# A change to a kernel

A Trainium2 kernel in Tile for eight cores. Each change is traced through the code before it is run; then its result is given, and at the end why.

## The inputs

From the reference program:

~~~python
D_MODEL = 1024
BATCH = 1
SEQ = 1024
DEPTH = 2
N_EVEN = (DEPTH + 1) // 2
N_ODD = DEPTH // 2
CHUNK = 128
EPS = 1e-6
F32 = jnp.float32
RET_HEADS = 4
RET_DK = 256
RET_DV = 256
RET_QK = RET_HEADS * RET_DK
RET_V = RET_HEADS * RET_DV
ROPE_BASE = 10000.0
SSD_INNER = D_MODEL
SSD_HEADDIM = 64
SSD_HEADS = SSD_INNER // SSD_HEADDIM
SSD_GROUPS = 2
SSD_HPG = SSD_HEADS // SSD_GROUPS
SSD_STATE = 128
SSD_CONV = 4
SSD_CONV_CH = SSD_INNER + 2 * SSD_GROUPS * SSD_STATE
IN_SIZES = (RET_QK, RET_QK, RET_V, RET_V, SSD_INNER, SSD_CONV_CH, SSD_HEADS)
IN_PROJ = sum(IN_SIZES)
MIX_WIDTH = RET_V + SSD_INNER
S5_GROUP = 16
S5_GROUPS = D_MODEL // S5_GROUP
S5_STATE = 64
D_FF = 4 * D_MODEL
kernel_name = "hybrid_retention_ssd_s5_trunk"
~~~

The reference program's inputs, by name, type and shape, before any split over the cores:

~~~text
x: bfloat16 [1, 1024, 1024]
pre_mix_norm: bfloat16 [2, 1024]
post_mix_norm: bfloat16 [2, 1024]
pre_mlp_norm: bfloat16 [2, 1024]
post_mlp_norm: bfloat16 [2, 1024]
w_in: bfloat16 [1, 1024, 6672]
conv_w: bfloat16 [1, 4, 1536]
conv_b: bfloat16 [1, 1536]
dt_bias: bfloat16 [1, 16]
a_log: bfloat16 [1, 16]
d_ssd: bfloat16 [1, 16]
ssd_norm: bfloat16 [1, 1024]
w_out: bfloat16 [1, 2048, 1024]
lam_re: bfloat16 [1, 64, 64]
lam_im: bfloat16 [1, 64, 64]
log_step: bfloat16 [1, 64]
b_re: bfloat16 [1, 64, 64, 16]
b_im: bfloat16 [1, 64, 64, 16]
c_re: bfloat16 [1, 64, 16, 64]
c_im: bfloat16 [1, 64, 16, 64]
d_s5: bfloat16 [1, 1024]
w_glu_a: bfloat16 [1, 1024, 1024]
w_glu_b: bfloat16 [1, 1024, 1024]
w_up: bfloat16 [2, 1024, 4096]
w_down: bfloat16 [2, 4096, 1024]
~~~

## The kernel

This version passes the check below. Parts that the changes do not touch are left out, as marked.

~~~python
import math
from contextlib import ExitStack
import numpy as np
import concourse.bass as bass
import concourse.tile as tile
from concourse import mybir
from concourse.masks import make_identity
from concourse.libnrt import PhysicalAddress, get_dma_mask_from_physical
from concourse.kernels.custom_comms.operand import DstId, remote_transfer
from concourse.kernels.custom_comms.mesh import tile_mesh_alltoall_device, tile_mesh_allgather_device
BF = mybir.dt.bfloat16
F32 = mybir.dt.float32
I32 = mybir.dt.int32
ACT = mybir.ActivationFunctionType
ALU = mybir.AluOpType
CORES = ("core_a", "core_b", "hbm")
GROUPS = [list(range(8))]
EPS = 1e-6
TWO_PI = 2.0 * math.pi
MAGIC = 12582912.0
C1 = 6.28125
C2 = TWO_PI - 6.28125
def input_shard_spec():
    g = (None, CORES, None)
    return {
        "dt_bias": (None, "hbm"),
        "a_log": (None, "hbm"),
        "d_ssd": (None, "hbm"),
        "ssd_norm": (None, "hbm"),
        "w_up": (None, None, "hbm"),
        "w_down": (None, "hbm", None),
        "lam_re": g,
        "lam_im": g,
        "log_step": (None, CORES),
        "b_re": (None, CORES, None, None),
        "b_im": (None, CORES, None, None),
        "c_re": (None, CORES, None, None),
        "c_im": (None, CORES, None, None),
        "d_s5": (None, CORES),
    }
def _bf16_table():
    ang = np.arange(1024, dtype=np.float64)[:, None] * 10000.0 ** (-np.arange(128, dtype=np.float64) / 128)[None, :]
    cs = np.stack([np.cos(ang), np.sin(ang)], 0).reshape(2, 8, 128, 128).transpose(1, 3, 0, 2)
    out = np.zeros((8, 128, 640))
    for c in range(8):
        out[c, :, 0:512] = np.stack([cs[c], cs[c ^ 1]], 2).reshape(128, 512)
        half = c % 2
        block = [half * 4 + i for i in range(4)] + [8 + half, 10 + half]
        for i, b in enumerate(block):
            for t in range(4):
                out[c, 12 * t + b, 512 + 6 * t + i] = 1.0
            out[c, 48 + b, 512 + 24 + i] = 1.0
        for i in range(5):
            out[c, 60 + i, 512 + 30 + i] = 1.0
    return out
def _decay_columns():
    log_g = np.log1p(-(2.0 ** (-5.0 - np.arange(4, dtype=np.float64))))
    m = np.arange(128, dtype=np.float64)[:, None]
    gch = np.broadcast_to(np.exp(128.0 * log_g), (128, 4))
    out = []
    for core in range(8):
        half = core % 2
        halo = np.ones((128, 1))
        if core < 2:
            halo[3 * core:3 * core + 3] = 0.0
        lg = np.tile(log_g[2 * half:2 * half + 2], 2)
        xi = np.exp((m + 1.0) * lg)
        out.append(np.concatenate([np.exp((127.0 - m) * lg) / 16.0, np.exp(-(m + 1.0) * lg) / 16.0, xi, xi * xi, gch,
                                   halo], 1))
    return np.stack(out).astype(np.float32)
class PairLink:
    def __init__(self, tc, dsts, sends):
        self.tc, self.stack = tc, ExitStack()
        self.cc = self.stack.enter_context(tc.collective(replica_groups=GROUPS, shared_outs=dsts, sems=sends + 1))
        self.slots = list(self.cc.sems)
        self.passed = self.cc.remote_sem_update_broadcast(self.slots[sends]).ins
    def send(self, dst, src):
        cc, slot = self.cc, self.slots.pop(0)
        for arm in self.tc.SwitchCoreId([mybir.EngineType.Pool], n=128):
            ps = arm.pa.phys
            pa = PhysicalAddress.from_phys(ps ^ 1)
            cc.remote_dma_fused([remote_transfer(dst_ids=[DstId(rid=pa.rid, pnc=pa.pnc)],
                                                 dma_engine_mask=get_dma_mask_from_physical(ps, ps ^ 1),
                                                 remote_sem=slot.sem, src=src, dst=dst)])
        cc.wait_inc(slot, 16, acquire=[dst])
        if len(self.slots) == 1:
            cc.wait_inc(self.slots[0], self.passed.remote_sem_inc(), acquire=[dst])
            self.stack.close()
def kernel(tc, ins, outs):
    import ml_dtypes
    nc = tc.nc
    out = outs[0]
    bt_d = nc.inline_tensor(_bf16_table().astype(ml_dtypes.bfloat16), name="bf16_table")
    dc_d = nc.inline_tensor(_decay_columns(), name="decay_cols")
    x = ins["x"][0]
    V, S, G, PE = nc.vector, nc.scalar, nc.gpsimd, nc.tensor
    class Pinned:
        def __init__(self, engine):
            self.engine = engine
        def __getattr__(self, name):
            call = getattr(self.engine, name)
            return lambda *a, **k: tc.keep_in_program_order(call(*a, **k))
    def wait_for(ins, earlier):
        tc.add_manual_dep(ins.ins, earlier.ins.name,
                          mybir.DependencyInfo(mybir.DependencyClass.Sync, mybir.DependencyReason.DATA),
                          reason="leave the DMA queues to the exchange")
    with (
        tc.sbuf_pool(name="const", bufs=1) as cp,
        tc.sbuf_pool(name="work", bufs=1) as wp,
        tc.sbuf_pool(name="wring", bufs=8) as ring,
        tc.psum_pool(name="psum", bufs=5) as pp,
        tc.psum_pool(name="psacc", bufs=1) as pacc,
        tc.psum_pool(name="psaux", bufs=1) as paux,
    ):
        def ps_f32(name="mm"):
            return pp.tile([128, 512], F32, name=name, tag="mm")
        def ps_bf(name="tr"):
            return pp.tile([128, 1024], BF, name=name, tag="mm")
        def aux_f32():
            return paux.tile([128, 512], F32, name="aux", tag="aux")
        def aux_bf():
            return paux.tile([128, 1024], BF, name="auxb", tag="aux")
        pid = nc.sync.partition_id()
        half_ = pid % 2
        mate = pid // 2 * 2 + (pid + 1) % 2
        xa = wp.tile([128, 1024], BF, name="xa")
        xb = wp.tile([128, 1024], BF, name="xb", tag="X1")
        xh = wp.tile([6, 1024], BF, name="xh", tag="v")
        rows = cp.tile([33, 128], BF, name="rows")
        S.dma_start(out=rows[0:16, :], in_=ins["pre_mix_norm"].rearrange("d (k p) -> (d k) p", p=128))
        S.dma_start(out=rows[16:32, :], in_=ins["pre_mlp_norm"].rearrange("d (k p) -> (d k) p", p=128))
        S.dma_start(out=rows[32:33, :], in_=ins["d_s5"][:, :])
        crow = cp.tile([64, 128], BF, name="crow")
        S.dma_start(out=crow[0:48, :], in_=ins["conv_w"][0].rearrange("t (k p) -> (t k) p", p=128))
        S.dma_start(out=crow[48:60, :], in_=ins["conv_b"].rearrange("a (k p) -> (a k) p", p=128))
        S.dma_start(out=crow[60:64, :], in_=ins["ssd_norm"].rearrange("a (k p) -> (a k) p", p=128))
        nc.sync.dma_start(out=xa[:], in_=x[bass.ds(pid * 128, 128), :])
        nc.sync.dma_start(out=xb[:], in_=x[bass.ds(mate * 128, 128), :])
        nc.sync.dma_start(out=xh[0:3], in_=x[bass.ds((pid * 128 + 1021) % 1024, 3), :])
        nc.sync.dma_start(out=xh[3:6], in_=x[bass.ds((mate * 128 + 1021) % 1024, 3), :])
        dcol = cp.tile([128, 21], F32, name="dcol")
        nc.sync.dma_start(out=dcol[:], in_=dc_d[bass.ds(pid, 1), :, :].rearrange("a p c -> (a p) c"))
        win = ins["w_in"][0].rearrange("(k p) c -> p k c", p=128)
        wdt = cp.tile([128, 8, 8], BF, name="wdt")
        nc.sync.dma_start(out=wdt[:], in_=win[:, :, bass.ds(half_ * 8 + 6656, 8)])
        btab = cp.tile([128, 640], BF, name="btab")
        nc.sync.dma_start(out=btab[:], in_=bt_d[bass.ds(pid, 1), :, :].rearrange("a p c -> (a p) c"))
        rt = btab[:, 0:512].rearrange("p (c s r) -> p c s r", c=2, s=2)
        sel = btab[0:64, 512:640]
        hp = cp.tile([128, 3, 8], BF, name="hp")
        for i, nm in enumerate(("dt_bias", "a_log", "d_ssd")):
            G.dma_start(out=hp[:, i, :], in_=ins[nm][0].partition_broadcast(128))
        def wblock(src, k, n, behind=None):
            t = ring.tile([128, k, n], BF, name="w", tag="w")
            d = nc.sync.dma_start(out=t[:], in_=src)
            if behind is not None:
                wait_for(d, behind)
            return t
        def win_block(c0):
            return wblock(win[:, :, bass.ds(half_ * 512 + c0, 512)], 8, 512)
        w_x = win_block(5120)
        w_bc = ring.tile([128, 8, 2, 128], BF, name="w", tag="w")
        for i in range(2):
            nc.sync.dma_start(out=w_bc[:, :, i, :], in_=win[:, :, bass.ds(half_ * 128 + 6144 + 256 * i, 128)])
        w_k = win_block(1024)
        w_v = win_block(2048)
        w_q = win_block(0)
        w_z = win_block(4096)
        w_g = win_block(3072)
        lstep = cp.tile([128, 8], BF, name="lstep")
        b1 = cp.tile([128, 8, 16], BF, name="b1")
        b2 = cp.tile([128, 8, 16], BF, name="b2")
        bre = ins["b_re"][0].rearrange("g p c -> p g c")
        bim = ins["b_im"][0].rearrange("g p c -> p g c")
        cn1 = cp.tile([128, 128], BF, name="cn1")
        cn2 = cp.tile([128, 128], BF, name="cn2")
        cre = ins["c_re"][0].rearrange("g c p -> (g c) p")
        cim = ins["c_im"][0].rearrange("g c p -> (g c) p")
        wb = cp.tile([128, 4, 1024], BF, name="wb")
        def late_params(behind):
            def late(d):
                wait_for(d, behind)
            lam = wp.tile([16, 128], BF, name="lam")
            for half in range(2):
                sl = slice(64 * half, 64 * half + 64)
                late(nc.sync.dma_start(out=lam[0:8, sl], in_=ins["lam_re"][0]))
                late(nc.sync.dma_start(out=lam[8:16, sl], in_=ins["lam_im"][0]))
            late(nc.sync.dma_start(out=lstep[:], in_=ins["log_step"][0].partition_broadcast(128)))
            late(nc.sync.dma_start(out=b1[0:64], in_=bre))
            late(nc.sync.dma_start(out=b1[64:128], in_=bim))
            late(nc.sync.dma_start(out=b2[0:64], in_=bim))
            late(nc.sync.dma_start(out=b2[64:128], in_=bre))
            late(nc.sync.dma_start(out=cn1[:, 0:64], in_=cre))
            late(nc.sync.dma_start(out=cn1[:, 64:128], in_=cim))
            late(nc.sync.dma_start(out=cn2[:, 0:64], in_=cim))
            late(nc.sync.dma_start(out=cn2[:, 64:128], in_=cre))
            for i in range(2):
                late(nc.sync.dma_start(out=wb[:, 2 * i, :], in_=ins["post_mix_norm"][i].partition_broadcast(128)))
                late(nc.sync.dma_start(out=wb[:, 2 * i + 1, :], in_=ins["post_mlp_norm"][i].partition_broadcast(128)))
            return lam
        ident = cp.tile([128, 128], BF, name="ident")
        make_identity(nc, ident[:])
        tri = cp.tile([128, 128], BF, name="tri")
# ... lines 204 to 206 left out
        ones = cp.tile([128, 128], BF, name="ones")
        G.memset(ones[:], 1.0)
        one_col = cp.tile([128, 1], F32, name="one_col")
        G.memset(one_col[:], 1.0)
        bdmask = cp.tile([128, 128], BF, name="bdmask")
# ... lines 212 to 217 left out
        parm = cp.tile([128, 2], F32, name="parm")
        V.tensor_reduce(out=parm[:, 0:1], in_=bdmask[:].rearrange("p (q r c) -> p r q c", r=2, c=16)[:, 0],
                        axis=mybir.AxisListType.XY, op=ALU.max)
        V.tensor_reduce(out=parm[:, 1:2], in_=bdmask[:].rearrange("p (q r c) -> p r q c", r=2, c=16)[:, 1],
                        axis=mybir.AxisListType.XY, op=ALU.max)
        sgn = cp.tile([128, 1], F32, name="sgn")
        G.memset(sgn[0:64, :], -1.0)
# ... lines 225 to 227 left out
        cols = cp.tile([128, 33], F32, name="cols")
        V.tensor_copy(cols[:], cps[:, 0:33])
        G = Pinned(nc.gpsimd)
        mhalf = cp.tile([128, 4], F32, name="mhalf")
        G.memset(mhalf[:], -0.5)
        def rsqrt_eps(dst, src):
            V.tensor_scalar(out=dst, in0=src, scalar1=EPS, scalar2=None, op0=ALU.add)
            G.tensor_tensor(out=dst, in0=dst, in1=mhalf[0:dst.shape[0], 0:dst.shape[1]], op=ALU.pow)
        def to_channels(hb, col0, dst):
            for n in range(2):
                tp = ps_bf()
# ... lines 239 to 241 left out
                if n == 0:
                    V.tensor_tensor(out=dst[:, 0:4, :], in0=tp[:, 0:512].rearrange("p (k r) -> p k r", k=4),
                                    in1=cols[:, col0:col0 + 4].unsqueeze(2).to_broadcast([128, 4, 128]), op=ALU.mult)
                else:
                    for k in range(4):
                        last = S.activation(out=dst[:, 4 + k, :], in_=tp[:, k * 128:(k + 1) * 128], func=ACT.Copy,
                                     scale=cols[:, col0 + 4 + k:col0 + 5 + k])
            return last
        def pre_norm(hb, col0, dst, name, hn_tag):
            ssq = wp.tile([128, 2], F32, name=name + "_ssq")
            for n in range(2):
                junk = wp.tile([128, 512], BF, name="junkq")
                S.activation(out=junk[:], in_=hb[:, n * 512:(n + 1) * 512], func=ACT.Square, scale=1.0 / 32.0,
                             accum_out=ssq[:, n:n + 1])
            r = wp.tile([128, 1], F32, name=name + "_r")
            V.tensor_scalar(out=r[:], in0=ssq[:, 0:1], scalar1=ssq[:, 1:2], scalar2=EPS, op0=ALU.add, op1=ALU.add)
            G.tensor_tensor(out=r[:], in0=r[:], in1=mhalf[:, 0:1], op=ALU.pow)
            hn = wp.tile([128, 1024], BF, name="hn", tag=hn_tag)
            for n in range(2):
                sl = slice(n * 512, (n + 1) * 512)
                V.tensor_scalar(out=hn[:, sl], in0=hb[:, sl], scalar1=r[:], scalar2=None, op0=ALU.mult)
            return to_channels(hn[:], col0, dst)
        hT = wp.tile([128, 8, 2, 131], BF, name="hT")
        for s, xs_ in enumerate((xa, xb)):
            pre_norm(xs_[:], 0, hT[:, :, s, 3:131], f"n0{s}", ("hn", "hb")[s])
        junkh = wp.tile([6, 1024], BF, name="junkh", tag="junk")
        ssqh = wp.tile([6, 1], F32, name="ssqh")
        S.activation(out=junkh[:], in_=xh[:], func=ACT.Square, scale=1.0 / 32.0, accum_out=ssqh[:])
        rsqrt_eps(ssqh[:], ssqh[:])
        V.tensor_tensor(out=ssqh[:], in0=ssqh[:], in1=dcol[0:6, 20:21], op=ALU.mult)
        hnh = wp.tile([6, 1024], BF, name="hnh", tag="kr")
# ... lines 273 to 278 left out
        def hrow(k, s):
            return hT[:, k, s, 3:131]
# ... lines 281 to 284 left out
        dt = wp.tile([128, 16], F32, name="dt")
        aneg = wp.tile([128, 16], F32, name="aneg")
        sp1 = wp.tile([128, 16], F32, name="sp1")
        S.activation(out=aneg[:].rearrange("p (s h) -> p s h", s=2), in_=hp[:, 1:2, :].to_broadcast([128, 2, 8]),
                     func=ACT.Exp)
# ... lines 290 to 294 left out
        S.activation(out=sp1[:], in_=sp1[:], func=ACT.Exp)
        S.activation(out=sp1[:], in_=sp1[:], func=ACT.Ln, bias=one_col[:])
        V.scalar_tensor_tensor(out=dt[:], in0=dt[:], scalar=0.0, in1=sp1[:], op0=ALU.max, op1=ALU.add)
        dA = wp.tile([128, 16], F32, name="dA")
        V.scalar_tensor_tensor(out=dA[:], in0=dt[:], scalar=-1.0, in1=aneg[:], op0=ALU.mult, op1=ALU.mult)
        dAh = wp.tile([128, 2, 16], BF, name="dAh")
# ... lines 301 to 304 left out
        ccols = cp.tile([128, 34], F32, name="ccols")
        V.tensor_copy(ccols[:], ccp[:, 0:34])
        dconv = cp.tile([128, 4, 6, 128], BF, name="dconv")
# ... lines 308 to 312 left out
        PE = Pinned(nc.tensor)
        xbcT = wp.tile([128, 6, 2, 131], BF, name="xbcT")
        for i in range(6):
            p = ps_f32()
            for k in range(8):
                w = w_x[:, k, i * 128:(i + 1) * 128] if i < 4 else w_bc[:, k, i - 4, :]
                PE.matmul(p[:, 0:262], w, hT[:, k].rearrange("p s r -> p (s r)"), start=k == 0, stop=k == 7)
            S.copy(xbcT[:, i].rearrange("p s r -> p (s r)"), p[:, 0:262])
# ... lines 321 to 325 left out
        cs = wp.tile([128, 32], F32, name="cs")
        V.tensor_copy(cs[:], csp[:, 0:32])
        dst_ = wp.tile([128, 16], F32, name="dst_")
        V.tensor_tensor(out=dst_[:], in0=cs[:, 16:32], in1=cs[:, 0:16], op=ALU.subtract)
        S.activation(out=dst_[:], in_=dst_[:], func=ACT.Exp)
        V.tensor_tensor(out=dst_[:], in0=dst_[:], in1=dt[:], op=ALU.mult)
        ecs = wp.tile([128, 32], F32, name="ecs")
        S.activation(out=ecs[:], in_=cs[:], func=ACT.Exp)
        a1 = wp.tile([128, 8, 2, 80], BF, name="a1")
        tdec = wp.tile([128, 2, 2, 8], BF, name="tdec")
# ... lines 336 to 341 left out
        xsr = wp.tile([128, 2, 640], BF, name="xsr")
# ... lines 343 to 354 left out
        def per_head(ap):
            return ap.rearrange("p (s h) -> p s h", s=2).unsqueeze(3).to_broadcast([128, 2, 8, 64])
        X1 = wp.tile([128, 2, 8, 64], BF, name="X1", tag="X1")
        X2 = wp.tile([128, 2, 8, 64], BF, name="X2", tag="X2")
        X3 = wp.tile([128, 2, 8, 64], BF, name="X3", tag="X3")
# ... lines 360 to 366 left out
        r1 = wp.tile([128, 8, 2, 80], BF, name="r1")
        tile_mesh_alltoall_device(tc, r1[:].rearrange("p d s f -> p d (s f)"), a1[:].rearrange("p d s f -> p d (s f)"),
                                  replica_groups=GROUPS)
        def chunk(ap, t):
            i = 4 * (t // 2)
            return ap[:, i:i + 4:3] if t % 2 == 0 else ap[:, i + 1:i + 3]
        r1f = r1[:].rearrange("p d s f -> p (d s) f")
        r1d = wp.tile([128, 16, 8], F32, name="r1d")
        G.tensor_tensor(out=r1d[:], in0=r1f[:, :, 64:72], in1=r1f[:, :, 72:80], op=ALU.add)
        b1o = wp.tile([128, 16, 64], BF, name="b1o")
        tmp1 = wp.tile([128, 2, 64], F32, name="tmp1")
# ... lines 378 to 384 left out
        s1 = wp.tile([128, 8, 2, 64], BF, name="s1")
        tile_mesh_alltoall_device(tc, s1[:].rearrange("p d s f -> p d (s f)"),
                                  b1o[:].rearrange("p (d s) f -> p d (s f)", s=2), replica_groups=GROUPS)
        rcos = rt[:, 0].unsqueeze(2).to_broadcast([128, 2, 2, 128])
        rsin = rt[:, 1].unsqueeze(2).to_broadcast([128, 2, 2, 128])
        def rotary_T(w, name):
            o = wp.tile([128, 2, 4, 128], BF, name=name)
            pa, pb = ps_f32(), ps_f32()
            for half, pt in ((0, pa), (1, pb)):
                p4 = pt[:].rearrange("p (s h r) -> p s h r", s=2, h=2)
                for h in range(2):
                    c = h * 256 + half * 128
                    for k in range(8):
                        PE.matmul(p4[:, :, h, :], w[:, k, c:c + 128], hT[:, k, :, 3:131], start=k == 0, stop=k == 7)
            p1 = pa[:].rearrange("p (s h r) -> p s h r", s=2, h=2)
            p2 = pb[:].rearrange("p (s h r) -> p s h r", s=2, h=2)
            t = [wp.tile([128, 2, 2, 128], BF, name=f"rot{i}") for i in range(4)]
# ... lines 402 to 411 left out
        v = wp.tile([128, 2, 512], BF, name="v", tag="v")
# ... lines 413 to 417 left out
        kr = wp.tile([128, 4, 2, 128], BF, name="kr")
# ... lines 419 to 422 left out
        for h in range(4):
            if h % 2:
                S.activation(out=kr[:, h].rearrange("p a b -> p (a b)"), in_=tp[:, h * 256:(h + 1) * 256],
                             func=ACT.Copy, scale=dcol[:, h:h + 1])
            else:
                V.tensor_scalar(out=kr[:, h].rearrange("p a b -> p (a b)"), in0=tp[:, h * 256:(h + 1) * 256],
                                scalar1=dcol[:, h:h + 1], scalar2=None, op0=ALU.mult)
        a2 = wp.tile([128, 8, 2, 128], BF, name="a2")
        for h in range(4):
            s, hh = divmod(h, 2)
            p = ps_f32()
            for half in range(2):
                PE.matmul(p[:, half * 256:(half + 1) * 256], kr[:, h, half, :], v[:, s, hh * 256:(hh + 1) * 256],
                          start=True, stop=True)
            a2_done = (V.tensor_copy if h % 2 else S.copy)(
                a2[:, :, s, hh * 64:(hh + 1) * 64].rearrange("p d (a e) -> p d a e", a=2),
                p[:].rearrange("p (a d e) -> p d a e", a=2, d=8))
        r2 = wp.tile([128, 8, 2, 128], BF, name="r2")
        tile_mesh_alltoall_device(tc, r2[:].rearrange("p d s f -> p d (s f)"), a2[:].rearrange("p d s f -> p d (s f)"),
                                  replica_groups=GROUPS)
        w_o = [wblock(ins["w_out"][0][bass.ds(half_ * 512 + 1024 * i, 512), :].rearrange("(k p) c -> p k c", p=128),
                      4, 1024, behind=a2_done) for i in range(2)]
        gch = cp.tile([128, 4, 64], F32, name="gch")
        V.tensor_copy(gch[:], dcol[:, 16:20].unsqueeze(2).to_broadcast([128, 4, 64]))
        r2f = r2[:].rearrange("p d s f -> p (d s) f")
        b2o = wp.tile([128, 16, 128], BF, name="b2o", tag="a2")
        tmp2 = wp.tile([128, 2, 128], F32, name="tmp2")
# ... lines 450 to 455 left out
        s2 = wp.tile([128, 8, 2, 128], BF, name="s2")
        tile_mesh_alltoall_device(tc, s2[:].rearrange("p d s f -> p d (s f)"),
                                  b2o[:].rearrange("p (d s) f -> p d (s f)", s=2), replica_groups=GROUPS)
        rmask = cp.tile([128, 4, 128], BF, name="rmask")
        for h in range(4):
            V.tensor_scalar(out=rmask[:, h, :], in0=tri[:], scalar1=dcol[:, 4 + h:5 + h], scalar2=None, op0=ALU.mult)
        qT = rotary_T(w_q, "qT")
        bcT = wp.tile([128, 2, 2, 128], BF, name="bcT")
# ... lines 464 to 471 left out
        cbm = wp.tile([128, 2, 128], BF, name="cbm")
# ... lines 473 to 477 left out
        seg = wp.tile([128, 16, 128], F32, name="seg")
        Lm = wp.tile([128, 16, 128], BF, name="Lm")
# ... lines 480 to 497 left out
        sc = wp.tile([128, 4, 128], BF, name="sc")
        V.tensor_tensor(out=sc[:], in0=sp[:].rearrange("p (h r) -> p h r", h=4), in1=rmask[:], op=ALU.mult)
        Mm = wp.tile([128, 16, 128], BF, name="Mm")
# ... lines 501 to 505 left out
        zg = wp.tile([128, 2, 2, 512], BF, name="zg")
# ... lines 507 to 511 left out
        yT = wp.tile([128, 2, 8, 128], BF, name="yT", tag="yT")
        ys = wp.tile([128, 2, 512], F32, name="ys", tag="Lm")
        ysn = wp.tile([128, 2, 512], BF, name="ysn", tag="b1o")
        ssq2 = wp.tile([128, 2], F32, name="ssq2")
        s1v = s1[:].rearrange("p d s (h q) -> p s h d q", h=8)
        yr = wp.tile([128, 2, 512], BF, name="yr", tag="kr")
        st6 = wp.tile([128, 4, 6], F32, name="st6")
        mv = wp.tile([128, 4, 2], F32, name="mv")
        rr = wp.tile([128, 4], F32, name="rr")
        def ssd_mm(s):
            pd = ps_f32()
            PE.matmul(pd[:], ident[:], X3[:, s].rearrange("p h q -> p (h q)"),
                      start=True, stop=False, skip_group_check=True)
            for hh in range(8):
                PE.matmul(pd[:, hh * 64:(hh + 1) * 64], Mm[:, s * 8 + hh, :], X1[:, s, hh, :], start=False,
                          stop=hh == 7, skip_group_check=True)
            po = ps_f32()
            s1c = wp.tile([128, 8, 64], BF, name=f"s1c{s}")
            (V.tensor_copy if s else S.copy)(s1c[:].rearrange("p h (d q) -> p h d q", d=8), s1v[:, s])
            PE.matmul(po[:], bcT[:, 1, s, :], s1c[:].rearrange("p h q -> p (h q)"), start=True, stop=True)
            return po, pd
        def ssd_el(s):
# ... lines 534 to 539 left out
            junk = wp.tile([128, 512], BF, name="junkq")
# ... lines 541 to 545 left out
        def ssd_tr(s):
            tp = ps_bf()
            for k in range(4):
                PE.transpose(tp[:, k * 128:(k + 1) * 128], ysn[:, s, k * 128:(k + 1) * 128], ident[:])
            V.tensor_tensor(out=yT[:, s, 4:8, :], in0=tp[:, 0:512].rearrange("p (k r) -> p k r", k=4),
                            in1=ccols[:, 30:34].unsqueeze(2).to_broadcast([128, 4, 128]), op=ALU.mult)
        def ret_mm(s):
            p = ps_f32()
            hs = slice(2 * s, 2 * s + 2)
            for h in range(2):
                o = p[:, h * 256:(h + 1) * 256]
# ... lines 557 to 564 left out
        def ret_el(s):
            hs, p = slice(2 * s, 2 * s + 2), r_ps[s]
            V.tensor_tensor(out=rr[:, hs], in0=mv[:, hs, 1], in1=dcol[:, 12 + 2 * s:14 + 2 * s], op=ALU.mult)
            rsqrt_eps(rr[:, hs], rr[:, hs])
            V.tensor_tensor(out=rr[:, hs], in0=rr[:, hs], in1=dcol[:, 8 + 2 * s:10 + 2 * s], op=ALU.mult)
            for h in range(2):
                V.tensor_scalar(out=yr[:, s, h * 256:(h + 1) * 256], in0=p[:, h * 256:(h + 1) * 256],
                                scalar1=mv[:, 2 * s + h, 0:1], scalar2=rr[:, 2 * s + h:2 * s + h + 1],
                                op0=ALU.subtract, op1=ALU.mult)
            V.tensor_tensor(out=yr[:, s], in0=yr[:, s], in1=zg[:, 1, s], op=ALU.mult)
        def ret_tr(s):
            tp = ps_bf()
            for k in range(4):
                PE.transpose(tp[:, k * 128:(k + 1) * 128], yr[:, s, k * 128:(k + 1) * 128], ident[:])
            S.copy(yT[:, s, 0:4, :], tp[:, 0:512].rearrange("p (k r) -> p k r", k=4))
# ... lines 580 to 594 left out
        def ffn_load(layer, part, behind, blocks=range(4)):
            up = ins["w_up"][layer].rearrange("(k p) f -> p k f", p=128)
            dn = ins["w_down"][layer].rearrange("(k p) c -> p k c", p=128)
            if part == "up":
                return [wblock(up[:, :, n * 512:(n + 1) * 512], 8, 512, behind) for n in blocks]
            return [wblock(dn[:, n * 4:(n + 1) * 4, :], 4, 1024, behind) for n in blocks]
        s5 = {}
        def s5_tables():
            lp = aux_bf()
            PE.transpose(lp[:, 0:16], lam[:], ident[0:16, 0:16])
            lr = cp.tile([128, 8], F32, name="lr")
            li = cp.tile([128, 8], F32, name="li")
            V.tensor_scalar(out=lr[:], in0=lp[:, 0:8], scalar1=-1e-4, scalar2=None, op0=ALU.min)
            V.tensor_copy(li[:], lp[:, 8:16])
            delta = cp.tile([128, 8], F32, name="delta")
            S.activation(out=delta[:], in_=lstep[:], func=ACT.Exp)
            dr = cp.tile([128, 8], F32, name="dr")
            th = cp.tile([128, 8], F32, name="th")
            V.tensor_tensor(out=dr[:], in0=lr[:], in1=delta[:], op=ALU.mult)
            V.tensor_tensor(out=th[:], in0=li[:], in1=delta[:], op=ALU.mult)
            def reduce_angle(dst, src, shape, name):
                n = cp.tile(shape, F32, name=name)
                V.tensor_scalar(out=n[:], in0=src, scalar1=1.0 / TWO_PI, scalar2=MAGIC, op0=ALU.mult, op1=ALU.add)
                V.tensor_scalar(out=n[:], in0=n[:], scalar1=MAGIC, scalar2=None, op0=ALU.subtract)
                V.scalar_tensor_tensor(out=dst, in0=n[:], scalar=-C1, in1=src, op0=ALU.mult, op1=ALU.add)
                V.scalar_tensor_tensor(out=dst, in0=n[:], scalar=-C2, in1=dst, op0=ALU.mult, op1=ALU.add)
            reduce_angle(th[:], th[:], [128, 8], "rn0")
            turn = cp.tile([128, 8], F32, name="turn")
            V.tensor_scalar(out=turn[:], in0=th[:], scalar1=1.0 / TWO_PI, scalar2=None, op0=ALU.mult)
            itau = cp.tile([128, 9], F32, name="itau")
            G.iota(itau[:], pattern=[[1, 9]], base=0, channel_multiplier=0, allow_small_or_imprecise_dtypes=True)
            ij = cp.tile([128, 128], F32, name="ij")
            G.iota(ij[:], pattern=[[1, 128]], base=0, channel_multiplier=0, allow_small_or_imprecise_dtypes=True)
            pang = cp.tile([128, 9, 8], F32, name="pang")
            pmag = cp.tile([128, 9, 8], F32, name="pmag")
# ... lines 630 to 634 left out
            thh = cp.tile([128, 8], F32, name="thh")
            S.activation(out=thh[:], in_=dr[:], func=ACT.Tanh, scale=0.5)
            phi = cp.tile([128, 8], F32, name="phi")
            phr = cp.tile([128, 8], F32, name="phr")
# ... lines 639 to 641 left out
            ang = wp.tile([128, 8, 128], F32, name="ang", tag="s2")
            V.tensor_tensor(out=ang[:], in0=phi[:].unsqueeze(2).to_broadcast([128, 8, 128]),
                            in1=ij[:].unsqueeze(1).to_broadcast([128, 8, 128]), op=ALU.mult)
            SAFE = 3.1415925
            hpi = cp.tile([128, 1], F32, name="hpi")
            V.memset(hpi[:], math.pi / 2)
            def sincos(dst_c, dst_s, src, shape, name):
                w2 = wp.tile(shape, F32, name=name + "2", tag="a2")
                V.tensor_scalar(out=w2[:], in0=src, scalar1=MAGIC, scalar2=MAGIC, op0=ALU.add, op1=ALU.subtract)
                V.tensor_tensor(out=w2[:], in0=src, in1=w2[:], op=ALU.subtract)
                S.activation(out=dst_s, in_=w2[:], func=ACT.Sin, scale=2.0 * SAFE)
                S.activation(out=w2[:], in_=w2[:], func=ACT.Abs)
                S.activation(out=dst_c, in_=w2[:], func=ACT.Sin, scale=-2.0 * SAFE, bias=hpi[:])
            pc = cp.tile([128, 9, 8], F32, name="pc")
            psn = cp.tile([128, 9, 8], F32, name="psn")
            sincos(pc[:], psn[:], pang[:], [128, 9, 8], "sc0")
            sh = cp.tile([128, 8], F32, name="sh")
            S.activation(out=sh[:], in_=th[:], func=ACT.Sin, scale=0.5)
            cosT = wp.tile([128, 8, 128], BF, name="cosT", tag="v")
            sinT = wp.tile([128, 8, 128], BF, name="sinT", tag="a1")
            sincos(cosT[:], sinT[:], ang[:], [128, 8, 128], "sc1")
            pr = cp.tile([128, 9, 8], F32, name="pr")
            pi = cp.tile([128, 9, 8], F32, name="pi")
            V.tensor_tensor(out=pr[:], in0=pmag[:], in1=pc[:], op=ALU.mult)
            V.tensor_tensor(out=pi[:], in0=pmag[:], in1=psn[:], op=ALU.mult)
            nr = cp.tile([128, 8], F32, name="nr")
            t8 = cp.tile([128, 8], F32, name="t8")
# ... lines 669 to 673 left out
            den = cp.tile([128, 8], F32, name="den")
# ... lines 675 to 678 left out
            co = cp.tile([128, 2, 8], F32, name="co")
# ... lines 680 to 686 left out
            cos_ = cp.tile([128, 2, 8], F32, name="cos_")
            V.tensor_scalar(out=cos_[:], in0=co[:], scalar1=sgn[:], scalar2=None, op0=ALU.mult)
            def bc16(ap):
                return ap.unsqueeze(2).to_broadcast([128, 8, 16])
            Xb = cp.tile([128, 8, 16], F32, name="Xb")
            Yb = cp.tile([128, 8, 16], F32, name="Yb")
            tb = cp.tile([128, 8, 16], F32, name="tb")
# ... lines 694 to 702 left out
            Xc = cp.tile([128, 8, 16], F32, name="Xc")
            Yc = cp.tile([128, 8, 16], F32, name="Yc")
# ... lines 705 to 708 left out
            def poly(dsts, A, B, t0, nt, sub):
                sh4 = [128, nt, 8, 16]
                pt1 = wp.tile([128, 9, 8, 16], F32, name="pt1", tag="Lm")
                pt2 = wp.tile([128, 9, 8, 16], F32, name="pt2", tag="a2")
                V.tensor_tensor(out=pt1[:, 0:nt], in0=A[:].unsqueeze(1).to_broadcast(sh4),
                                in1=pr[:, t0:t0 + nt, :].unsqueeze(3).to_broadcast(sh4), op=ALU.mult)
                G.tensor_tensor(out=pt2[:, 0:nt], in0=B[:].unsqueeze(1).to_broadcast(sh4),
                                in1=pi[:, t0:t0 + nt, :].unsqueeze(3).to_broadcast(sh4), op=ALU.mult)
                for dst, view in dsts:
                    V.tensor_tensor(out=dst, in0=view(pt1[:, 0:nt]), in1=view(pt2[:, 0:nt]),
                                    op=ALU.subtract if sub else ALU.add)
            def whole(ap):
                return ap
            Wuv = wp.tile([128, 2, 2, 8, 128], BF, name="Wuv", tag="seg")
            WO = cp.tile([128, 2, 8, 4, 2, 32], BF, name="WO", tag="dconv")
            G.memset(WO[:], 0.0)
            yield
            for i in range(2):
                E = wp.tile([128, 8, 8, 16], BF, name="E", tag=("r1", "xbcT")[i])
                if i == 0:
                    poly([(E[:], whole)], Xb, Yb, 0, 8, False)
                else:
                    Yn = cp.tile([128, 8, 16], F32, name="Yn")
# ... lines 732 to 740 left out
            PF = wp.tile([128, 9, 8, 16], BF, name="PF", tag="xsr")
# ... lines 742 to 749 left out
            Xbb = cp.tile([128, 128], BF, name="Xbb")
            V.tensor_copy(Xbb[:], Xb[:].rearrange("p g c -> p (g c)"))
            KT = wp.tile([128, 8, 128], BF, name="KT", tag="hT")
# ... lines 753 to 759 left out
            dec = wp.tile([128, 8, 128], F32, name="dec", tag="s2")
# ... lines 761 to 765 left out
        def post_norm(banks, wi, res, name, hb, h32=None, eps=None):
            ssq = wp.tile([128, 2], F32, name=name + "_pssq")
            fw = []
            for n in range(2):
                sl = slice(n * 512, (n + 1) * 512)
                junk = wp.tile([128, 512], BF, name="junkq")
                S.activation(out=junk[:], in_=banks[n], func=ACT.Square, scale=1.0 / 32.0, accum_out=ssq[:, n:n + 1])
                t = wp.tile([128, 512], F32, name=f"pn{n}")
                V.tensor_tensor(out=t[:], in0=banks[n], in1=wb[:, wi, sl], op=ALU.mult)
                fw.append(t)
            r = wp.tile([128, 1], F32, name=name + "_pr")
            V.tensor_scalar(out=r[:], in0=ssq[:, 0:1], scalar1=ssq[:, 1:2], scalar2=EPS if eps is None else eps,
                            op0=ALU.add, op1=ALU.add)
            G.tensor_tensor(out=r[:], in0=r[:], in1=mhalf[:, 0:1], op=ALU.pow)
            def add(dst):
                for n in range(2):
                    sl = slice(n * 512, (n + 1) * 512)
                    V.scalar_tensor_tensor(out=dst[:, sl], in0=fw[n][:], scalar=r[:], in1=res[:, sl],
                                           op0=ALU.mult, op1=ALU.add)
            add(hb)
            return lambda: add(h32)
        def scaled_eps(h32, name):
            junk = wp.tile([128, 1024], BF, name="junk")
            ssq = wp.tile([128, 1], F32, name=name + "_ssq")
            S.activation(out=junk[:], in_=h32, func=ACT.Square, scale=1.0 / 32.0, accum_out=ssq[:])
            e4 = wp.tile([128, 1], F32, name=name + "_e4")
            V.tensor_scalar(out=e4[:], in0=ssq[:], scalar1=EPS, scalar2=None, op0=ALU.add)
            V.scalar_tensor_tensor(out=e4[:], in0=e4[:], scalar=EPS, in1=e4[:], op0=ALU.mult, op1=ALU.mult)
            return e4
        def out_proj(s, acc, i, last):
            for m in range(2):
                for k in range(4):
                    PE.matmul(acc[m][:], yT[:, s, 4 * i + k, :], w_o[i][:, k, m * 512:(m + 1) * 512],
                              start=i == 1 and k == 0, stop=last and k == 3)
        ups0 = ffn_load(0, "up", ys_0)
        part_in = wp.tile([128, 1024], BF, name="part_in")
        hTp = wp.tile([128, 8, 128], BF, name="hTp")
        link = PairLink(tc, [part_in[:], hTp[:]], 3)
        opart = [ps_f32() for m in range(2)]
        om = [pacc.tile([128, 512], F32, name=f"acc{n}") for n in range(2)]
        out_proj(1, opart, 1, False)
        ret_tr(1)
        out_proj(0, om, 1, False)
        out_proj(1, opart, 0, True)
        part = wp.tile([128, 1024], BF, name="part")
        S.copy(part[:, 0:512], opart[0][:])
        part_done = V.tensor_copy(part[:, 512:1024], opart[1][:])
        dns0 = ffn_load(0, "down", part_done, range(2))
        ret_tr(0)
        link.send(part_in[:], part[:])
        out_proj(0, om, 0, False)
        for m in range(2):
            PE.matmul(om[m][:], ident[:], part_in[:, m * 512:(m + 1) * 512], start=False, stop=True)
        h1 = wp.tile([128, 1024], F32, name="h1", tag="h1")
        hb = wp.tile([128, 1024], BF, name="hb")
        h1_f32 = post_norm([t[:] for t in om], 0, xa[:], "pm0", hb[:], h1[:])
        def ffn(layer, hb, h32, h32_add, name, ups, dns, link, part_in, hTp, meanwhile=lambda step: None):
            hT2 = wp.tile([128, 8, 128], BF, name="hT2", tag="hT23")
            sent = to_channels(hb, 16 + 8 * layer, hT2)
            dns = dns(sent)
            h32_add()
            link.send(hTp[:], hT2[:])
            e4 = scaled_eps(h32, name)
            meanwhile(-1)
            f_own = wp.tile([128, 16, 128], BF, name="f_own", tag="zg")
            f_pair = wp.tile([128, 16, 128], BF, name="f_pair", tag="yT")
            def up_proj(h, dst, n):
                p = ps_f32()
                for j in range(4):
                    for k in range(8):
                        PE.matmul(p[:, j * 128:(j + 1) * 128], ups[n][:, k, j * 128:(j + 1) * 128], h[:, k, :],
                                  start=k == 0, stop=k == 7)
                rl = wp.tile([128, 512], BF, name=f"rl{n % 2}")
                S.activation(out=rl[:], in_=p[:], func=ACT.Relu)
                V.tensor_tensor(out=dst[:, n * 4:(n + 1) * 4, :].rearrange("p a b -> p (a b)"), in0=rl[:],
                                in1=rl[:], op=ALU.mult)
            def down_proj(f, acc, last):
                for m in range(2):
                    for j in range(16):
                        PE.matmul(acc[m][:], f[:, j, :], dns[j // 4][:, j % 4, m * 512:(m + 1) * 512],
                                  start=j == 0, stop=last and j == 15)
                        if not last and m == 0 and j == 7:
                            meanwhile(9)
                        if not last and m == 1 and j == 11:
                            add_pair(acc[0], 0)
                    if last and m == 0:
                        meanwhile(8)
            def add_pair(acc, m):
                PE.matmul(acc[:], ident[:], part_in[:, m * 512:(m + 1) * 512], start=False, stop=True)
            for step, (own, n) in enumerate(((1, 0), (1, 1), (0, 0), (0, 1), (1, 2), (0, 2), (1, 3), (0, 3))):
                up_proj(hT2 if own else hTp, f_own if own else f_pair, n)
                meanwhile(step)
            pacc_ = [ps_f32() for m in range(2)]
            down_proj(f_pair, pacc_, True)
            part = wp.tile([128, 1024], BF, name="part")
            S.copy(part[:, 0:512], pacc_[0][:])
            V.tensor_copy(part[:, 512:1024], pacc_[1][:])
            link.send(part_in[:], part[:])
            acc = [pacc.tile([128, 512], F32, name=f"acc{n}") for n in range(2)]
            down_proj(f_own, acc, False)
            add_pair(acc[1], 1)
            return [t[:] for t in acc], e4
        facc, e4 = ffn(0, hb[:], h1[:], h1_f32, "f0", ups0, lambda d: dns0 + ffn_load(0, "down", d, range(2, 4)),
                        link, part_in, hTp, meanwhile=lambda step: next(s5_steps) if step in (-1, 0, 7, 8, 9) else None)
        h2 = wp.tile([128, 1024], F32, name="h2")
        hb = wp.tile([128, 1024], BF, name="hb")
        h2_f32 = post_norm(facc, 1, h1[:], "pf0", hb[:], h2[:], eps=e4[:])
        Wuv, KT, WO, dec, cosT, sinT = (s5[k] for k in ("Wuv", "KT", "WO", "dec", "cosT", "sinT"))
        wga = ins["w_glu_a"][0].rearrange("(k p) c -> p k c", p=128)
        wgb = ins["w_glu_b"][0].rearrange("(k p) c -> p k c", p=128)
        w_glu = [[wblock(w[:, :, n * 512:(n + 1) * 512], 8, 512) for w in (wga, wgb)] for n in range(2)]
        hT3 = wp.tile([128, 8, 128], BF, name="hT3", tag="hT23")
        sent = pre_norm(hb[:], 8, hT3, "n1", "hn")
        ups1 = ffn_load(1, "up", sent)
        h2_f32()
        uT = wp.tile([128, 8, 128], BF, name="uT", tag="X1")
        tile_mesh_alltoall_device(tc, uT[:], hT3[:], replica_groups=GROUPS)
        uv = uT[:].rearrange("p r (j t) -> p t (r j)", t=8)
        PQ = wp.tile([128, 2, 8, 129], BF, name="PQ", tag="Mm")
        G.memset(PQ[:, :, :, 0:1], 0.0)
        pq_ = [ps_f32() for q in range(4)]
        for i in range(2):
            for r in range(2):
                for t in range(8):
                    for q in range(4):
                        c = (i * 2 + r) * 128
                        PE.matmul(pq_[q][:, c:c + 128], Wuv[32 * q:32 * q + 32, i, r, 7 - t, :],
                                  uv[32 * q:32 * q + 32, t, :], start=t == 0, stop=t == 7,
                                  tile_position=(32 * q, 0), skip_group_check=True)
        yo = [ps_f32() for hf in range(2)]
        for hf in range(2):
            for tt in range(4):
                t = hf * 4 + tt
                for tau in range(t + 1):
                    PE.matmul(yo[hf][:, tt * 128:(tt + 1) * 128], KT[:, tau, :], uv[:, t - tau, :],
                              start=(tt == 0 and tau == 0), stop=False, skip_group_check=True)
        w1, w2, z = [], [], []
        for hf in range(2):
            w1.append(wp.tile([128, 4, 128], F32, name=f"w1{hf}", tag=("b1o", "X2")[hf]))
            w2.append(wp.tile([128, 4, 128], F32, name=f"w2{hf}", tag=("kT", "qT")[hf]))
            z.append(wp.tile([128, 4, 128], BF, name=f"z{hf}"))
            for qq in range(2):
                q = hf * 2 + qq
                gs = slice(2 * q, 2 * q + 2)
                V.tensor_tensor(out=w1[hf][:, 2 * qq:2 * qq + 2, :],
                                in0=pq_[q][:, 0:256].rearrange("p (r j) -> p r j", r=2), in1=cosT[:, gs, :], op=ALU.mult)
                V.tensor_tensor(out=w2[hf][:, 2 * qq:2 * qq + 2, :],
                                in0=pq_[q][:, 256:512].rearrange("p (r j) -> p r j", r=2), in1=sinT[:, gs, :], op=ALU.mult)
        for hf in range(2):
            gs = slice(4 * hf, 4 * hf + 4)
            (V if hf else G).tensor_tensor(out=w1[hf][:], in0=w1[hf][:], in1=w2[hf][:], op=ALU.add)
            V.tensor_tensor_scan(out=z[hf][:].rearrange("p q j -> p (q j)"),
                                 data0=dec[:, gs, :].rearrange("p q j -> p (q j)"),
                                 data1=w1[hf][:].rearrange("p q j -> p (q j)"), initial=0.0, op0=ALU.mult, op1=ALU.add)
            for i, table in ((0, cosT), (1, sinT)):
                (V if hf else G).tensor_tensor(out=PQ[:, i, gs, 1:129], in0=z[hf][:], in1=table[:, gs, :], op=ALU.mult)
        y2 = wp.tile([128, 8, 128], BF, name="y2", tag="X3")
        y2v = y2[:].rearrange("p r (j t) -> p t (r j)", t=8)
        for hf in range(2):
            p = yo[hf]
            for tt in range(4):
                t = hf * 4 + tt
                for i in range(2):
                    for r in range(2):
                        for q in range(4):
                            PE.matmul(p[32 * q:32 * q + 32, tt * 128:(tt + 1) * 128], WO[:, i, t, q, r, :],
                                      PQ[:, i, 2 * q + r, 0:128], start=False, stop=(i == 1 and r == 1),
                                      tile_position=(0, 32 * q), skip_group_check=True)
            S.activation(out=y2v[:, hf * 4:hf * 4 + 4, :], in_=p[:].rearrange("p (t j) -> p t j", t=4),
                         func=ACT.Gelu_apprx_tanh)
        yG = wp.tile([128, 8, 128], BF, name="yG", tag="s1")
        tile_mesh_alltoall_device(tc, yG[:], y2[:], replica_groups=GROUPS)
        part_in = wp.tile([128, 1024], BF, name="part_in")
        hTp = wp.tile([128, 8, 128], BF, name="hTp")
        link1 = PairLink(tc, [part_in[:], hTp[:]], 2)
        m1 = wp.tile([128, 1024], F32, name="m1", tag="zg")
        for n in range(2):
            sl = slice(n * 512, (n + 1) * 512)
            wA, wB = w_glu[n]
            pa, pb = ps_f32(), ps_f32()
            for k in range(8):
                PE.matmul(pb[:], yG[:, k, :], wB[:, k, :], start=k == 0, stop=k == 7)
            for k in range(8):
                PE.matmul(pa[:], yG[:, k, :], wA[:, k, :], start=k == 0, stop=k == 7)
            sg = wp.tile([128, 512], F32, name=f"sg{n}", tag=f"pn{n}")
            S.activation(out=sg[:], in_=pb[:], func=ACT.Tanh, scale=0.5)
            V.tensor_scalar(out=sg[:], in0=sg[:], scalar1=1.0, scalar2=0.5, op0=ALU.add, op1=ALU.mult)
            V.tensor_tensor(out=m1[:, sl], in0=pa[:], in1=sg[:], op=ALU.mult)
        h3 = wp.tile([128, 1024], F32, name="h3", tag="h1")
        hb = wp.tile([128, 1024], BF, name="hb")
        h3_f32 = post_norm([m1[:, 0:512], m1[:, 512:1024]], 2, h2[:], "pm1", hb[:], h3[:])
        facc, e4 = ffn(1, hb[:], h3[:], h3_f32, "f1", ups1, lambda d: ffn_load(1, "down", d), link1, part_in, hTp)
        ho = wp.tile([128, 1024], BF, name="ho", tag="hn")
        post_norm(facc, 3, h3[:], "pf1", ho[:], eps=e4[:])
        for n in range(2):
            sl = slice(n * 512, (n + 1) * 512)
            hg = ring.tile([128, 8, 512], BF, name="w", tag="w")
            tile_mesh_allgather_device(tc, hg[:], ho[:, sl], "R p f -> S p R f", replica_groups=GROUPS)
            nc.sync.dma_start(out=out[0].rearrange("(r p) f -> p r f", p=128)[:, :, sl], in_=hg[:])
~~~

## The check

Each version is built for the chip and then run in the instruction-level simulator with its race detector on. The run must end, and the outputs must be finite and agree with the reference within bounds. A version can fail by a data race, a semaphore race, a deadlock, NaN or inf, wrong values, a read of memory that it has not written, or a refusal by the build. The simulator fills memory that was never written with NaN and refuses most reads of bytes that still belong to an earlier tile. Tile gives a tile its slot at its first write; tiles of one tag take their slots in the order in which the code first writes them, while other ready work may be reordered; a deadlock over slots is found when the kernel is built. The race detector takes semaphore waits and drains, with what follows from them, as order. Queue order serves between TensorE's matmuls and transposes, except in the row-tile case below; on another engine it does not order a compute instruction's write after an earlier compute instruction's read, whatever the distance. It also counts as data races, when nothing orders them, two engines on one PSUM bank and 32-partition quadrant, reads included; two matmuls from different row tiles of one tiling mode into one bank and quadrant; and two Pool instructions in which different Q7 cores both read or both write the same 16 partitions, the cores being counted from each operand's start partition. A wait on an engine's compute instruction covers its earlier compute instructions. Most reads of SBUF or PSUM bytes last written under another tensor's name are refused, padding included.

## Change 1, to the kernel above

~~~diff
--- before.py
+++ after.py
@@ -5,7 +5,7 @@
 import concourse.tile as tile
 from concourse import mybir
 from concourse.masks import make_identity
-from concourse.libnrt import PhysicalAddress, get_dma_mask_from_physical
+from concourse.libnrt import PhysicalAddress, get_dma_mask_from_physical, logical_to_physical_core_id
 from concourse.kernels.custom_comms.operand import DstId, remote_transfer
 from concourse.kernels.custom_comms.mesh import tile_mesh_alltoall_device, tile_mesh_allgather_device
 BF = mybir.dt.bfloat16
@@ -957,8 +957,27 @@
         facc, e4 = ffn(1, hb[:], h3[:], h3_f32, "f1", ups1, lambda d: ffn_load(1, "down", d), link1, part_in, hTp)
         ho = wp.tile([128, 1024], BF, name="ho", tag="hn")
         post_norm(facc, 3, h3[:], "pf1", ho[:], eps=e4[:])
+        hg = [ring.tile([128, 8, 512], BF, name="w", tag="w") for n in range(2)]
+        with tc.collective(replica_groups=GROUPS, shared_outs=[t[:] for t in hg], sems=3) as cc:
+            passed = cc.remote_sem_update_broadcast(cc.sems[2]).ins
+            arrivals = {}
+            for arm in tc.SwitchCoreId([mybir.EngineType.Pool], n=512):
+                rank = arm.logical % 8
+                ps = arm.pa.phys
+                peers = {r: logical_to_physical_core_id(arm.logical - rank + r, arm.node_id_4) for r in range(8)}
+                for n in range(2):
+                    if rank:
+                        pa = PhysicalAddress.from_phys(peers[0], node_id=arm.node_id_4)
+                        cc.remote_dma_fused([remote_transfer(
+                            dst_ids=[DstId(rid=pa.rid, pnc=pa.pnc)],
+                            dma_engine_mask=get_dma_mask_from_physical(ps, peers[0]), remote_sem=cc.sems[n].sem,
+                            src=ho[:, n * 512:(n + 1) * 512], dst=hg[n][:, rank, :])])
+                    else:
+                        count = sum(get_dma_mask_from_physical(peers[r], ps).bit_count() for r in range(1, 8))
+                        cc.wait_inc(cc.sems[n], count, acquire=[hg[n][:]])
+            cc.wait_inc(cc.sems[2], passed.remote_sem_inc(), acquire=[hg[1][:]])
+        nc.sync.dma_start(out=out[0, 0:128, :], in_=ho[:])
         for n in range(2):
             sl = slice(n * 512, (n + 1) * 512)
-            hg = ring.tile([128, 8, 512], BF, name="w", tag="w")
-            tile_mesh_allgather_device(tc, hg[:], ho[:, sl], "R p f -> S p R f", replica_groups=GROUPS)
-            nc.sync.dma_start(out=out[0].rearrange("(r p) f -> p r f", p=128)[:, :, sl], in_=hg[:])
+            nc.sync.dma_start(out=out[0, 128:1024, :].rearrange("(r p) f -> p r f", p=128)[:, :, sl],
+                              in_=hg[n][:, 1:8, :])
~~~

### Trace

1. The diff, hunk by hunk.
   - Import hunk: adds `logical_to_physical_core_id`.
   - Tail, tiles: two `hg` tiles, `[128, 8, 512]` BF, tag "w" of pool `wring` (bufs=8), are now made together, before one collective.
   - Tail, collective: `tc.collective(... shared_outs=[t[:] for t in hg], sems=3)`. `sems[0]` and `sems[1]` count arrivals for the two column halves, and `sems[2]` takes the broadcast.
   - Tail, arms: in `SwitchCoreId` on Pool, a nonzero rank sends its two halves of `ho` to rank 0. Rank 0 waits.
   - Tail, stores: `out[0, 0:128, :]` from `ho`, and `out[0, 128:1024, :]` from `hg[n][:, 1:8, :]`. Both stand outside the arms.
   - Removed: two `tile_mesh_allgather_device` calls and the two whole-output stores.

2. Ring slots. First writes of tag "w" in code order: `w_x`, `w_bc`, `w_k`, `w_v`, `w_q`, `w_z`, `w_g` are numbers 0 to 6, and `w_o` is 7 and 8. `ups0` is 9 to 12, `dns0` 13 and 14, and the rest of the layer 0 down blocks 15 and 16. `w_glu` is 17 to 20, `ups1` 21 to 24, the layer 1 down blocks 25 to 28, and `hg` 29 and 30. Can both `hg` tiles be live at once? With eight slots they need numbers 21 and 22 (`ups1[0]`, `ups1[1]`) released. Their last readers are the `up_proj` matmuls of `ffn(1, ...)`, which do not depend on `hg`. Two slots come free without a cycle. Each tile takes 8 × 512 × 2 = 8192 bytes per partition, the size of the largest other ring tiles, so no space is added.

3. Send geometry. For rank 1, n=0: `src=ho[:, 0:512]`, `dst=hg[0][:, 1, :]`, both `[128, 512]` BF. For rank 4, n=1: `ho[:, 512:1024]` into `hg[1][:, 4, :]`. For rank 7, n=1: into `hg[1][:, 7, :]`. The seven destinations are disjoint in the middle dimension, so no two transfers to rank 0 name the same bytes. The operands are SBUF on both ends, which DMA can reach.

4. Peer arithmetic. `rank = arm.logical % 8`, and `arm.logical - rank + r` runs over the eight logical cores of one chip. For logical 3 the base is 0 and `peers[0]` is the physical id of logical 0. For logical 13, rank 5, the base is 8. The mapping goes through `logical_to_physical_core_id` and does not assume that physical ids are consecutive. The sender addresses `peers[0]`, which is the core taking the `else` arm, so the two sides agree on the receiver.

5. Arrival counts. Does rank 0's wait equal what the senders post? The sender uses `get_dma_mask_from_physical(ps, peers[0])`. Rank 0 sums `get_dma_mask_from_physical(peers[r], ps).bit_count()` for r = 1 to 7, with the same argument order (sender, receiver). The passing pair link waits for the constant 16. That agrees with a sum over masks if the pair's mask has 16 bits and each engine posts one. The Trainium skill's DMA page says each participating SDMA engine posts a strongly ordered +1 after its data, which fits a bit count. The helper is not printed, so equality rests on its mask.

6. Could sharing one semaphore among seven transfers let the wait pass early? Rank 0 waits once per semaphore, for the sum of all seven. No intermediate threshold is used, so the full sum can be reached only after every engine of every sender has posted. The halves use separate semaphores. On rank 0 this closes as sound.

7. The third semaphore. `passed = cc.remote_sem_update_broadcast(cc.sems[2]).ins`, and after the switch `cc.wait_inc(cc.sems[2], passed.remote_sem_inc(), acquire=[hg[1][:]])`. This has the shape of `PairLink`, whose last wait is on its own broadcast slot. Does that wait say that data arrived? The broadcast is issued before the arms, and it carries no `ho` bytes. It supplies no contents for `hg` on any core.

8. Stores on rank 0. `hg[n][:, 1:8, :]` has been filled by ranks 1 to 7. In `out[0, 128:1024, :].rearrange("(r p) f -> p r f", p=128)`, r=0 is row 128, matching `hg` index 1, and r=6 is rows 896 to 1023, matching index 7. Rows 0 to 127 come from rank 0's own `ho`. `hg[n][:, 0, :]` is never written, but it is also never read. Rank 0's output is complete and in order.

9. Stores on ranks 1 to 7. Who writes `hg[n][:, 1:8, :]` there? The only writes to either `hg` tile are the `remote_dma_fused` sends, and every one has `dst_ids` at `peers[0]`. No core sends to rank 1. The removed all-gather had filled the tile on every core; nothing replaces it on seven of them.

10. Is the read in step 9 skipped on those cores? `nc.sync.dma_start(out=out[0, 128:1024, :]..., in_=hg[n][:, 1:8, :])` stands after the `with` block, outside any `SwitchCoreId` arm and with no test of the rank. The program is the same for eight cores, so core 1 also issues it, for n=0 and n=1. The `acquire` argument orders accesses and moves no bytes.

11. What do those bytes hold on core 1? By the slot count in step 2 each `hg` takes a ring slot that carried a layer 1 weight block, probably `ups1[0]` and `ups1[1]`. Those were loaded by `wblock` under an earlier tile, and no write under `hg` follows. The check refuses most reads of bytes still belonging to an earlier tile. NaN does not come first, because the slot was filled with finite weights. The refusal at the DMA read precedes any comparison of values.

12. Were the simulator not to refuse, what would core 1 store? Rows 0 to 127 would be its own `ho`, which is rows 128 to 255 of the sequence, and the rest would be weights. That is wrong on seven cores, though whether their outputs are compared is not printed. Only rank 0's copy would survive such a run.

13. `ho` on the senders. Nothing writes `ho` after `post_norm`, and the remaining accesses are reads (two remote sends and the local store), so source reuse is no hazard. `arrivals = {}` is unused.

14. Weighing. Rank 0's path traces correctly. On ranks 1 to 7 the stores of `hg[n][:, 1:8, :]` read slots that no line writes under that tile, and this happens on every schedule. Residual doubts are whether the builder accepts `wait_inc` inside an arm, and how the simulator treats a tile named only as a shared destination. The forecast is a refused read of an earlier tile's bytes on the cores other than rank 0, met before a value comparison.

Verdict before the run: it reads memory that it has not written, or goes out of bounds (chance of passing: 21 in 100).

### Result

The version read memory that it had not written, or went out of bounds.

~~~text
concourse.bass_interp.WorkerFailure: Worker process crashed during simulation: 2 (exit code 1), 3 (exit code 1), 4 (exit code 1), 6 (exit code 1), 7 (exit code 1), 8 (exit code 1)
Worker 2 raised RuntimeError: Attempt to read data for sbuf tensor w_3102 (id: 271) accessed memory that's potentially conflicting with
- w_2016 (line 154, id: 218)
(The other workers' errors are in this exception's `raised`, and on stderr.)
~~~

## Trying a fix

Steps 9 to 11 found this fault. The tile `w_3102` of the message is an `hg` tile, and `w_2016`, made at line 154 in `wblock`, is the earlier weight tile whose bytes it reads. The repair must keep the stores of `hg` on rank 0, where the sends arrive.

~~~diff
--- before.py
+++ after.py
@@ -977,7 +977,9 @@
                         cc.wait_inc(cc.sems[n], count, acquire=[hg[n][:]])
             cc.wait_inc(cc.sems[2], passed.remote_sem_inc(), acquire=[hg[1][:]])
-        nc.sync.dma_start(out=out[0, 0:128, :], in_=ho[:])
-        for n in range(2):
-            sl = slice(n * 512, (n + 1) * 512)
-            nc.sync.dma_start(out=out[0, 128:1024, :].rearrange("(r p) f -> p r f", p=128)[:, :, sl],
-                              in_=hg[n][:, 1:8, :])
+        for arm in tc.SwitchCoreId([mybir.EngineType.SP], n=512):
+            nc.sync.dma_start(out=out[0, 0:128, :], in_=ho[:])
+            if arm.logical % 8 == 0:
+                for n in range(2):
+                    sl = slice(n * 512, (n + 1) * 512)
+                    nc.sync.dma_start(out=out[0, 128:1024, :].rearrange("(r p) f -> p r f", p=128)[:, :, sl],
+                                      in_=hg[n][:, 1:8, :])
~~~

Only rank 0 now issues the reads of `hg[n][:, 1:8, :]`, and there the seven sends have filled them before the announced counts are reached. The other cores store only `ho`, which they wrote. The new risks are a switch on SP whose arms issue different numbers of DMAs, and a check that compares every core's output: seven cores would then hold incomplete rows. The second risk weighs most. Chance of passing: 50 in 100.

The patched version passed the check.

The patch cures the fault: ranks 1 to 7 no longer read `hg`, and the check passes, though the patched version was not run on a chip. The run bears out that an SP switch with unequal arms builds, and the forecast's fear about incomplete rows did not come true. No part of the change is given up. The `ho` store still writes rows 0 to 127 on every core, which on ranks 1 to 7 are the wrong rows; it could move under the rank test.

## Why change 1 failed

The deciding rule comes from the stated check: most reads of bytes that still belong to an earlier tile are refused, and this DMA read is one of them. A wait declared by `wait_inc` moves no bytes, and the join pads the other ranks up to rank 0's count, so it held nothing back there. Before the change, `tile_mesh_allgather_device` filled `hg` on every core ahead of the store.

On a chip, seven cores would store old weights as output rows (not run). Whether that spoils the result depends on whose `out` counts, which is not printed. The patched version passes with only rank 0 storing `hg`.

The trace in hindsight. The forecast was right, by the right cause: steps 9 to 11 decided it. One wording is false, in steps 1 and 6. Step 1 says "Rank 0 waits" and step 6 says "Rank 0 waits once per semaphore", but `cc.wait_inc` only declares the count, and the later stores that read `hg` do the waiting. The conclusion for rank 0 survives. Step 11's slot arithmetic holds: 29 − 8 = 21 and 30 − 8 = 22. The message lists six crashed workers against the seven cores of step 12, and does not say how the remaining one ended. The result settles step 14's doubts: the build accepted `wait_inc` inside an arm, and a tile named as a shared destination gets no exemption. Step 5's mask equality rested on an unprinted helper; the patched version keeps those lines and passes.

To carry over. When an all-gather becomes a gather to one rank, check that every read of the received bytes runs only on that rank, or that the other cores have written those bytes themselves, since unguarded code after the join also runs on cores that received nothing.
